# A change to a kernel

A Trainium2 kernel in raw Bass. Each change is traced through the code before it is run; then its result is given, and at the end why.

## The inputs

From the reference program:

~~~python
D_MODEL = 1024
BATCH = 1
SEQ = 1024
DEPTH = 2
DEC_BATCH = 1
DEC_SEQ = 32
PAST_LEN = 512
CHUNK = 64
QBLOCK = 128
HEAD_DIM = 64
ROPE_THETA = 10000.0
EPS = 1e-6
NEG = -1e30
A_HEADS = 4
A_KV_HEADS = 2
A_GROUP = A_HEADS // A_KV_HEADS
WINDOW = 128
B_HEADS = 4
B_SUB = HEAD_DIM // 2
C_HEADS = 4
C_NOPE = 64
C_ROPE = 32
C_QK = C_NOPE + C_ROPE
C_V = 64
C_Q_RANK = 256
C_KV_RANK = 128
M_HEADS = 4
N_MEM = 256
D_FF = 2816
CONV_W = 3
MIX_WIDTH = A_HEADS * HEAD_DIM + B_HEADS * HEAD_DIM + C_HEADS * C_V + M_HEADS * HEAD_DIM
IN_SIZES = (A_HEADS * HEAD_DIM, A_KV_HEADS * HEAD_DIM, A_KV_HEADS * HEAD_DIM,
            2 * B_HEADS * B_SUB, 2 * B_HEADS * B_SUB, B_HEADS * HEAD_DIM,
            C_Q_RANK, C_KV_RANK, C_ROPE, M_HEADS * HEAD_DIM)
IN_COLS = sum(IN_SIZES)
kernel_name = "hybrid_stream_encoder_step"
~~~

The reference program's inputs, by name, type and shape:

~~~text
x_prompt: float32 [1, 1024, 1024]
x_sample: float32 [1, 32, 1024]
cache_a_k: float32 [2, 1, 128, 2, 64]
cache_a_v: float32 [2, 1, 128, 2, 64]
cache_b_k: float32 [2, 1, 512, 8, 32]
cache_b_v: float32 [2, 1, 512, 4, 64]
cache_c_kv: float32 [2, 1, 512, 128]
cache_c_pe: float32 [2, 1, 512, 32]
cache_mem_k: float32 [2, 1, 256, 4, 64]
cache_mem_v: float32 [2, 1, 256, 4, 64]
state_conv: float32 [2, 1, 2, 5632]
mem_prompt: float32 [1, 256, 1024]
norm1_g: float32 [2, 1024]
w_in: float32 [2, 1024, 1952]
a_qn_g: float32 [2, 64]
a_kn_g: float32 [2, 64]
a_sinks: float32 [2, 4]
b_qn_g: float32 [2, 32]
b_kn_g: float32 [2, 32]
b_lambda: float32 [2, 4, 32]
b_subln_g: float32 [2, 64]
c_cq_g: float32 [2, 256]
c_ckv_g: float32 [2, 128]
c_wuq: float32 [2, 256, 384]
c_wukv: float32 [2, 128, 512]
c_qn_g: float32 [2, 96]
c_kn_g: float32 [2, 96]
m_norm_g: float32 [2, 1024]
m_wkv: float32 [2, 1024, 512]
m_qn_g: float32 [2, 64]
m_kn_g: float32 [2, 64]
w_o: float32 [2, 1024, 1024]
norm2_g: float32 [2, 1024]
f_win: float32 [2, 1024, 5632]
f_conv_w: float32 [2, 3, 5632]
f_conv_b: float32 [2, 5632]
f_wout: float32 [2, 2816, 1024]
~~~

## The kernel

This version passes the check below. Parts that the changes do not touch are left out, as marked.

~~~python
import concourse.bass as bass
from concourse import mybir
F32 = mybir.dt.float32
F32R = mybir.dt.float32r
ALU = mybir.AluOpType
ACT = mybir.ActivationFunctionType
AX = mybir.AxisListType
P = 128
DEPTH, D, SEQ, DEC, PAST = 2, 1024, 1024, 32, 512
KC = D // P
T = SEQ + DEC
PT_TILES = SEQ // P
TILES = PT_TILES + 1
# ... lines 14 to 20 left out
NMEM = 256
ROPE_COLS = 144
COL = dict(aq=0, akv=256, bq=512, bk=768, bv=1024, cq=1280, ckv=1536, mq=1696)
PW = 256
def build_program(nc, I, O, consts):
# ... lines 26 to 28 left out
    R_H = R_C + 11520
    R_X = R_H + 2 * KC * T * 4
    R_Q = R_X + KC * T * 4
    R_V = R_Q + KC * T * 4
    R_W = R_V + 13 * 256 * 4
    R_END = 229344
    names = [0]
    class Region:
        def __init__(self, start, end):
            self.at, self.end = start, end
        def take(self, name, shape, dtype=F32):
            n = 4
            for s in shape[1:]:
                n *= s
            names[0] += 1
            t = nc_alloc(f"{name}_{names[0]}", list(shape), dtype, offset=self.at)
# ... lines 45 to 50 stand in the diff
    head_mean_w = rc.take("head_mean_w", [P, P])
# ... lines 52 to 65 left out
    k_st = Region(R_X, R_Q).take("k_st", [P, 8, SEQ], F32R)
# ... lines 67 to 72 left out
    q2_hi = Region(R_Q, R_V).take("q2_hi", [P, 2, T], F32R)
# ... lines 74 to 84 stand in the diff
    o_tok_dram = nc.dram_tensor("o_tok_spill", [T, 512], F32, kind="Internal").ap()
    all_sems = []
    def sem(name):
        all_sems.append(nc.alloc_semaphore(name))
        return all_sems[-1]
    class S:
# ... lines 91 to 94 left out
        small_loaded = sem("small_loaded")
        data_loaded0 = sem("data_loaded0")
        data_loaded1 = sem("data_loaded1")
        out0 = sem("out0")
        out1 = sem("out1")
        out2 = sem("out2")
        out3 = sem("out3")
        hi_done = sem("hi_done")
        lo_done = sem("lo_done")
        z_done = sem("z_done")
        z_copied = sem("z_copied")
        sq_done = sem("sq_done")
# ... lines 107 to 112 stand in the diff
        res_out0 = sem("res_out0")
# ... lines 114 to 118 left out
        s_done = sem("s_done")
        nm_done = sem("nm_done")
        exp_done = sem("exp_done")
# ... lines 122 to 148 left out
        o_copied = sem("o_copied")
# ... lines 150 to 166 left out
    def end_of_block():
        nc.all_engine_barrier(sems_to_clear=sem_range)
    def chain(eng, sem):
        count = [0]
        def link(ins):
            count[0] += 1
            ins.then_inc(sem, 1)
            eng.wait_ge(sem, count[0])
        return link
# ... lines 176 to 184 left out
            def _(pool):
                pool.memset(ident[:, :], 0.0).then_inc(S.pool_step, 1)
                pool.wait_ge(S.pool_step, 1)
                pool.affine_select(out=ident[:, :], in_=ident[:, :], compare_op=ALU.not_equal, fill=1.0, base=0,
                                   pattern=[[-1, P]], channel_multiplier=1).then_inc(S.pool_step, 1)
            @block.sync
            def _(sp):
                sp.dma_start(x_in[:, 0:PT_TILES, :], I["x_prompt"][0].rearrange("(t p) d -> p t d", p=P)).then_inc(S.data_loaded0, 16)
                sp.dma_start(x_in[0:DEC, PT_TILES, :], I["x_sample"][0]).then_inc(S.data_loaded1, 16)
                sp.dma_start(rope[:, 0:PT_TILES, :], consts["rope"].rearrange("(t p) c -> p t c", p=P)).then_inc(S.small_loaded, 16)
                sp.dma_start(rope[0:DEC, PT_TILES, :], consts["rope"][PAST:PAST + DEC, :]).then_inc(S.small_loaded, 16)
                sp.wait_ge(S.small_loaded, 32)
# ... lines 197 to 221 left out
            def _(dve):
                dve.memset(mean_w[:, :], 1.0 / D)
                dve.memset(eps_c[:, :], EPS)
                dve.memset(head_mean_w[:, :], 0.0).then_inc(S.dve_step, 1)
                dve.wait_ge(S.dve_step, 1)
                dve.memset(head_mean_w[0:64, 0:64], 1.0 / HD)
                dve.memset(head_mean_w[64:128, 64:128], 1.0 / HD)
                add_squares(dve, sq)
# ... lines 230 to 240 left out
        def __init__(self, col0, banks, w):
            self.col0, self.banks = col0, banks
            self.root = w.take("root", [P, T])
            self.rinv = w.take("rinv", [P, T])
            self.h = w.take("h", [P, 2, T])
# ... lines 246 to 302 left out
        def sync(self, sp):
            layer, rows = self.layer, self.rows
            cw = I["f_conv_w"][layer].rearrange("j (c p) -> j c p", p=P)
            c2 = 2 * FC
            sp.dma_start(rows[2 * c2:2 * c2 + 8, 0, :], I["norm1_g"][layer].rearrange("(c p) -> c p", p=P)).then_inc(S.par_loaded, 16)
            sp.dma_start(rows[0:c2, 0, :], cw[0]).then_inc(S.par_loaded, 16)
            sp.dma_start(rows[c2:2 * c2, 0, :], cw[1]).then_inc(S.par_loaded, 16)
            sp.dma_start(rows[2 * c2 + 8:2 * c2 + 16, 0, :], I["norm2_g"][layer].rearrange("(c p) -> c p", p=P)).then_inc(S.par_loaded, 16)
            sp.dma_start(rows[2 * c2 + 16:2 * c2 + 24, 0, :], I["m_norm_g"][layer].rearrange("(c p) -> c p", p=P)).then_inc(S.par_loaded, 16)
            sp.dma_start(self.mem[:, :, :], I["mem_prompt"][0].rearrange("(t p) d -> p t d", p=P)).then_inc(S.mem_loaded, 16)
# ... lines 313 to 328 left out
        def sync_end(self, sp):
            sp.wait_ge(S.x_spilled, 16)
# ... lines 331 to 347 left out
        def tensor_rest(self, pe):
            for n in (1, 2):
                self.columns(pe, n)
# ... lines 351 to 405 left out
    class Piece:
        def __init__(self, p):
            self.product, self.zw, self.w_col, self.over_w = p["product"], p["zw"], p["w_col"], p["over_w"]
            self.copies, self.zsw, self.H, self.hd = p["copies"], p["zsw"], p["H"], p["hd"]
            self.rope_half, self.rope_first, self.rope_extra = p["rope_half"], p["rope_first"], p["rope_extra"]
            self.gain, self.cached, self.raw, self.stack, self.to = p["gain"], p["cached"], p["raw"], p["stack"], p["to"]
            self.res_out, self.v_out, self.placed = p["res_out"], p["v_out"], p["placed"]
            self.steps, self.n_el, self.computed, self.nblk, self.bw = p["steps"], p["n_el"], p["computed"], p["nblk"], p["bw"]
            self.gain_t, self.scale = None, p["scale"]
# ... lines 415 to 418 left out
        def splits(self):
            return self.stack in ("hhll", "hlhl")
# ... lines 421 to 431 stand in the diff
        r_n = max([p.n_el * nt for p in normed if p.rope_half for _, nt, _ in p.steps] +
# ... lines 433 to 439 stand in the diff
# ... lines 440 to 445 left out
# ... lines 446 to 455 stand in the diff
# ... lines 456 to 466 left out
        z_i = count(lambda p: p.computed)
# ... lines 468 to 476 left out
        w_pieces = [p for p in pieces if p.w_col is not None]
# ... lines 478 to 480 left out
        for i, p in enumerate(holders):
            if p.w_col is not None:
                if i == 0:
# ... lines 484 to 490 stand in the diff
# ... lines 491 to 516 left out
        def wait_bank(eng, x):
# ... lines 518 to 520 left out
            else:
# ... lines 522 to 530 stand in the diff
                    for kk in range(4):
                        if n:
                            sp.wait_ge(S.lo_done, 4 * (n - 1) + kk + 1)
# ... lines 534 to 545 stand in the diff
                n_v = 0
                for g, (p, s) in enumerate(G):
# ... lines 548 to 563 left out
                    if results_out(g):
                        sp.wait_ge(S.res_done, n_i[g] + 1)
                        for to, src in results_out(g):
                            sp.dma_start(to, src).then_inc(res_sem[n_i[g] % 2], 16)
# ... lines 568 to 571 left out
                for n in range(max(0, len(normed_steps) - 2), len(normed_steps)):
                    if sent(n):
# ... lines 574 to 582 stand in the diff
                    t0, nt, r = p.steps[s]
                    z = z_i[g]
# ... lines 585 to 591 stand in the diff
                                pe.wait_ge(S.data_loaded0, n_late)
                    if p.placed:
                        q, qs = p.placed(s)
# ... lines 595 to 601 stand in the diff
                            for k in range(KC):
                                if s == 0 and j == 0 and k % 2 == 0:
                                    pe.wait_ge(S.lo_done, 4 * w_pieces.index(p) + k // 2 + 1)
                                if norm and g == first_of[id(w_pieces[0])] and j == 0:
                                    norm.wait_low(pe, k)
                                pe.matmul(out, h_hi[:, k, c:c + r], w_hi[:, k, :], start=(k == 0), stop=False)
# ... lines 608 to 613 stand in the diff
# ... lines 614 to 620 left out
                    for n, (j, b, m) in enumerate(turned(g)):
# ... lines 622 to 624 left out
                        for i in range(m):
# ... lines 626 to 638 left out
                            last = pe.transpose(ps[0:p.bw, 4 + x % 4, i * P:i * P + r], src, ident[0:r, 0:r])
# ... lines 640 to 657 stand in the diff
                        act.wait_ge(w_sem[kk], 16 * (n + 1))
# ... lines 659 to 665 stand in the diff
# ... lines 666 to 669 left out
                    act.wait_ge(S.z_done, z_i[g] + 1)
# ... lines 671 to 680 stand in the diff
# ... lines 681 to 685 left out
                    act.wait_ge(S.z_copied, z_i[g] + 1)
# ... lines 687 to 702 left out
                def place(g):
                    p, s = G[g]
# ... lines 705 to 710 stand in the diff
                        if p.after:
                            src, hi, _ = after_views(g)
                            act.copy(hi, src).then_inc(S.tr_copied, 1)
# ... lines 714 to 735 left out
                for g in range(NG):
# ... lines 737 to 742 left out
                    if not early:
                        if g >= 1:
                            place(g - 1)
                        high(g)
# ... lines 747 to 754 stand in the diff
                def split(p):
                    n = w_pieces.index(p)
                    for kk in range(4):
# ... lines 758 to 764 stand in the diff
                    if p.scale is not None:
# ... lines 766 to 803 left out
                def results(g):
# ... lines 805 to 831 left out
                    else:
                        ins = dve.tensor_tensor(rg, ug, gb, ALU.mult)
# ... lines 834 to 856 left out
                for g in range(NG):
# ... lines 858 to 860 left out
                    if g >= 1:
# ... lines 862 to 869 stand in the diff
                for i, g in enumerate(steps):
# ... lines 871 to 879 left out
                    pool.wait_ge(S.z_copied, z_i[g] + 1)
# ... lines 881 to 885 left out
# ... lines 886 to 892 stand in the diff
        return [(zs, bank)]
    def frames(p_out, s_out, layer, pat="h d"):
        def f(t0, nt):
# ... lines 896 to 898 left out
# ... lines 899 to 908 stand in the diff
        es = w.take("es", [P, 2, 4])
        rden = w.take("rden", [P, 4, 4])
        osb = w.take("osb", [P, 4, 2 * P])
        one_head = tok is not None
        NJ = len(jobs)
        pv_jobs = [j for j in range(NJ) if not diff or j % 2 == 1]
        NPV = len(pv_jobs)
# ... lines 916 to 937 left out
        def n_out(p):
            return len(jobs[pv_jobs[p]]["out"])
# ... lines 940 to 950 left out
        o_sem = (S.out0, S.out1, S.out2, S.out3)
# ... lines 952 to 957 left out
        def upto(j, far):
            last = min(j + far, NJ - 1)
# ... lines 960 to 968 stand in the diff
                    if before(j):
                        pe.wait_ge(S.exp_done, before(j))
# ... lines 971 to 1033 left out
                for j in range(NJ + 1):
                    while issued <= (upto(j, 2) if j < NJ else NJ - 1):
# ... lines 1036 to 1049 stand in the diff
                    jb = jobs[j]
                    r, kn, nh = jb["rows"], jb["keys"], len(jb["heads"])
                    dve.wait_ge(S.s_done, j + 1)
# ... lines 1053 to 1109 left out
                for j in range(NJ):
# ... lines 1111 to 1114 left out
                    if p < NPV and pv_jobs[p] == j:
# ... lines 1116 to 1125 stand in the diff
                        pool.wait_ge(S.den_ready, j + 1)
# ... lines 1127 to 1134 stand in the diff
                    act.wait_ge(S.nm_done, j + 1)
                    if j >= 4:
                        if diff and j % 2 == 0:
                            act.wait_ge(S.p_ready, (j - 4) // 2 + 1)
                        else:
                            act.wait_ge(S.pt_done, first_group[sum(1 for q in pv_jobs if q <= j - 4)])
# ... lines 1141 to 1164 left out
                p = 0
# ... lines 1166 to 1171 stand in the diff
                            take_out(act, p - 2)
                        p += 1
# ... lines 1174 to 1202 stand in the diff
                kn = (t + 1) * P if prompt else PAST + DEC
# ... lines 1204 to 1231 left out
    def group_m(layer):
        norm = FirstNorm(layer)
        def mem_product(pe, t, r, out):
            for k in range(KC):
                last = pe.matmul(out, norm.mem_t[:, k, t * P:(t + 1) * P], w_mem[:, k, :], start=(k == 0), stop=(k == KC - 1))
# ... lines 1237 to 1243 stand in the diff
                  res_out=lambda t0, nt, r, rv: [(O["p_mem_k"][layer, 0, t0 * P:(t0 + 1) * P].rearrange("p h d -> p (h d)").unsqueeze(1), rv)],
                  v_out=lambda t0, nt, r: [(O["p_mem_v"][layer, 0, t0 * P:(t0 + 1) * P].rearrange("p h d -> p (h d)"), v_m[:, t0, :])]),
            piece(PAIRS, w_col=COL["mq"], copies=zs_copy, zsw=256, H=4, hd=HD, gain=I["m_qn_g"][layer], scale=HD ** -0.5,
                  stack="after", to=lambda t: (q2_hi, q2_lo, t * P)),
            piece([(0, 1, P), (1, 1, P)], H=4, hd=HD, cached=lambda s: kc[:, s, :],
                  stack="after", to=lambda t: (mk_hi, mk_lo, NMEM + t * P)),
        ], R_W2,
# ... lines 1251 to 1263 stand in the diff
            return slice(a, a + nt)
        bv = piece(PAIRS, w_col=COL["bv"], copies=lambda t0, nt, r, bank, zs: [(v_big[0:r, v_tiles(t0, nt), :], bank)],
                   v_out=lambda t0, nt, r: [(vo(t0, nt), v_big[0:r, v_tiles(t0, nt), :])])
# ... lines 1267 to 1286 stand in the diff
        def a_v_out(t0, nt, r):
# ... lines 1288 to 1298 left out
        def a_k_out(t0, nt, r, rv):
            if t0 == PT_TILES - 2:
                return [(O["p_a_k"][layer, 0].rearrange("p h d -> p (h d)"), rv[:, 1, :])]
# ... lines 1302 to 1308 stand in the diff
                  copies=lambda t0, nt, r, bank, zs: [(zs, bank[:, :, 0:128]), (v_a[0:r, v_tiles(t0, nt), :], bank[:, :, 128:256])],
                  stack="after", to=lambda t: (ak_hi, ak_lo, t * P if t < PT_TILES else SEQ + P),
# ... lines 1311 to 1325 stand in the diff
        cpe_s = late.take("cpe_s", [P, 4, 32])
        end = Region(R_END - 3072, R_END)
# ... lines 1328 to 1338 left out
        ckv = piece(PAIRS, w_col=COL["ckv"], zsw=160, copies=lambda t0, nt, r, bank, zs: [(zs, bank[:, :, 0:160])],
                    H=1, hd=128, rope_extra=True, gain=I["c_ckv_g"][layer], stack="plain", to=lambda t: (ckv_t, None, t * P),
# ... lines 1341 to 1353 left out
        pieces = [
            cq, q_up, ckv,
            keys(SINGLES[:-1], lambda t, r: ckv_t[:, t * P:t * P + r], lambda t, r: cpe_all[0:r, t, :], lambda t: t,
                 lambda s: (ckv, s // 2), lambda t: (k_st[:, 0::2, :], k_st[:, 1::2, :], t * P)),
            lat,
            keys([(t, 1, P) for t in range(4)] + [(4, 1, DEC)],
# ... lines 1360 to 1363 left out
        order = [(cq, s) for s in range(5)]
# ... lines 1365 to 1377 stand in the diff
                last = pe.matmul(ps[:, s0 + b, 0:BAND], lh, rh_[:, b * BAND:(b + 1) * BAND],
# ... lines 1379 to 1390 left out
        w_hi = w.take("w_hi", [P, 3, KC, P], F32R)
        w_lo = w.take("w_lo", [P, 3, KC, P], F32R)
        o_tok = w.take("o_tok", [P, TILES, 512])
        order = [0, 1, 6, 7, 4, 5, 2, 3]
# ... lines 1395 to 1397 left out
        w_sem = (S.w_loaded0, S.w_loaded1)
# ... lines 1399 to 1583 left out
        w_hi = w.take("w_hi", [P, 3, 1024], F32R)
        w_lo = w.take("w_lo", [P, 3, 1024], F32R)
# ... lines 1586 to 1595 left out
        w_sem = (S.w_loaded0, S.w_loaded1)
# ... lines 1597 to 1853 left out
                def multiply(i, j):
                    q = j // 2
                    dve.wait_ge(S.silu_done, 2 * i + q + 1)
                    dve.wait_ge(S.conv_done, 4 * i + j + 1)
                    if not (kind(i) == "first" and q == 0):
                        dve.wait_ge(S.act_lo, 2 * i + q)
                    dve.tensor_tensor(prod[:, 0:SEQ], cv[:, 0, 0:SEQ], cv[:, 1, 0:SEQ], ALU.mult)
                    dve.tensor_tensor(prod[:, SEQ:T], cv[:, 0, SEQ + 2:UPC - 2], cv[:, 1, SEQ + 2:UPC - 2], ALU.mult).then_inc(S.prod_done, 1)
# ... lines 1862 to 1916 left out
    def finish():
        w = Region(R_Q, R_END)
        yo = w.take("yo", [P, 2, D])
        with nc.Block() as block:
# ... lines 1921 to 1932 left out
            def _(act):
                for t in range(TILES):
                    r = tile_rows(t)
                    for g in range(2):
                        n = 2 * t + g
                        act.wait_ge(S.tr_done, n + 1)
                        if t >= 2 and g == 0:
                            act.wait_ge((S.out0, S.out1)[t % 2], 16 * (t // 2))
                        act.copy(yo[0:r, t % 2, g * 512:(g + 1) * 512], ps[0:r, n % 4, :]).then_inc(S.tr_copied, 1)
            @block.sync
            def _(sp):
                for t in range(TILES):
                    r = tile_rows(t)
                    sp.wait_ge(S.tr_copied, 2 * t + 2)
                    dst = O["y_prompt"][0, t * P:(t + 1) * P, :] if t < PT_TILES else O["y_sample"][0]
                    sp.dma_start(dst, yo[0:r, t % 2, :]).then_inc((S.out0, S.out1)[t % 2], 16)
                sp.wait_ge(S.out0, 16 * 5)
                sp.wait_ge(S.out1, 16 * 4)
# ... lines 1951 to 1959 stand in the diff
# ... lines 1960 to 1973 left out
    parts = []
# ... lines 1975 to 1982 left out
def kernel(**inputs):
# ... lines 1984 to 1988 left out
    arrays, ins, outs, consts = {}, {}, {}, {}
    for name in _INS:
        a = _np.ascontiguousarray(inputs[name])
        arrays[f"in_{name}"] = a
        ins[name] = nc.dram_tensor(f"in_{name}", a.shape, _mybir.dt.from_np(a.dtype), kind="ExternalInput").ap()
# ... lines 1994 to 1996 left out
    for name, shape in _OUTS:
        outs[name] = nc.dram_tensor(f"out_{name}", shape, _mybir.dt.float32, kind="ExternalOutput").ap()
# ... lines 1999 to 2001 left out
~~~

## The check

Each version is built for the chip and then run in the instruction-level simulator with its race detector on. The run must end, and the outputs must be finite and agree with the reference within bounds. A version can fail by a data race, a semaphore race, a deadlock, NaN or inf, wrong values, a read of memory that it has not written, or a refusal by the build. The simulator fills memory that was never written with NaN and refuses most reads of bytes that still belong to an earlier tile.

## Change 1, to the kernel above

~~~diff
--- before.py
+++ after.py
@@ -45,6 +45,17 @@
             self.at += (n + 31) // 32 * 32
             assert self.at <= self.end, (name, self.at - self.end)
             return t
+    class Regions:
+        def __init__(self, *regions):
+            self.regions = regions
+        def take(self, name, shape, dtype=F32):
+            n = 4
+            for s in shape[1:]:
+                n *= s
+            for r in self.regions:
+                if r.at + (n + 31) // 32 * 32 <= r.end:
+                    return r.take(name, shape, dtype)
+            raise AssertionError(name)
     rc = Region(R_C, R_H)
     ident = rc.take("ident", [P, P])
     mean_w = rc.take("mean_w", [P, P])
@@ -74,11 +85,15 @@
     q2_lo = Region(R_Q + 8 * T, R_V).take("q2_lo", [P, 2, T], F32R)
     v_big = Region(R_V, R_W).take("v_big", [P, 13, 256])
     sumsq = Region(R_V, R_W).take("sumsq", [P, T])
-    v_am = Region(R_W, R_END).take("v_am", [P, 10 * 128])
+    R_VAM = R_W + 47104
+    R_GAIN = R_VAM + 5120
+    v_am = Region(R_VAM, R_GAIN).take("v_am", [P, 10 * 128])
     v_a = v_am[:, :].rearrange("p (t c) -> p t c", c=128)
     v_m = v_am[:, 0:1024].rearrange("p (t c) -> p t c", c=256)
     ckv_t = Region(R_W, R_END).take("ckv_t", [P, T])
     R_W2 = R_W + 5120
+    kb_s = Region(R_W + 24576, R_END).take("kb_s", [P, 8, PAST + DEC], F32R)
+    kc_s = Region(R_W2, R_END).take("kc_s", [P, 8, PAST + DEC], F32R)
     ps = nc.alloc_psum_tensor("ps", [P, 8, 512], F32)
     x_spill = nc.dram_tensor("x_spill", [P, KC * T], F32, kind="Internal").ap()
     o_dram = nc.dram_tensor("o_spill", [KC * P, T], F32, kind="Internal").ap()
@@ -107,6 +122,8 @@
         ss_done = sem("ss_done")
         rt_done = sem("rt_done")
         dve_step = sem("dve_step")
+        att_step = sem("att_step")
+        loads_done = sem("loads_done")
         fin_done = sem("fin_done")
         tr_low = sem("tr_low")
         res_done = sem("res_done")
@@ -421,11 +438,19 @@
         @property
         def after(self):
             return self.stack in ("after", "after96")
-    def pieces_block(layer, pieces, start, loads=(), late_loads=(), norm=None, order=None, over_results=None, results_size=0):
+    class Stage:
+        def __init__(self, **parts):
+            self.sync, self.tensor, self.scalar = parts["sync"], parts["tensor"], parts["scalar"]
+            self.vector, self.gpsimd, self.hooks = parts["vector"], parts["gpsimd"], parts["hooks"]
+    def pieces_stage(layer, pieces, start, loads=(), late_loads=(), norm=None, order=None, over_results=None, results_size=0,
+                     joint=None, work=None, gains=None):
         w = Region(start, R_END)
         w_hi = w.take("w_hi", [P, KC, PW], F32R)
         w_lo = w.take("w_lo", [P, KC, PW], F32R)
+        w_raw = Region(start + KC * PW * 4, R_END).take("w_raw", [P, KC, PW])
+        w = work or w
         stage = w.take("stage", [P, 4, 2, PW])
+        z_bank = joint["z_bank"] if joint else 0
         normed = [p for p in pieces if p.normed]
         z_n = max(p.zsw * nt for p in normed for _, nt, _ in p.steps)
         e_n = max(p.n_el * nt for p in normed for _, nt, _ in p.steps)
@@ -433,7 +458,7 @@
                   [64])
         h_n = max(p.H * nt for p in normed for _, nt, _ in p.steps)
         s_n = max([p.nblk * p.bw * nt for p in pieces if p.splits for _, nt, _ in p.steps] + [0])
-        results_end = w.at + results_size
+        results_end = w.at + results_size if results_size else 0
         zs = w.take("zs", [P, 2, z_n])
         sq = w.take("sq", [P, e_n])
         u = w.take("u", [P, e_n])
@@ -446,10 +471,11 @@
         ss = w.take("ss", [P, 2, h_n])
         rt = w.take("rt", [P, 2, h_n])
         ri = w.take("ri", [P, h_n])
-        w.at = max(w.at, results_end)
+        if results_size:
+            w.at = max(w.at, results_end)
         spl = w.take("spl", [P, s_n], F32R) if s_n else None
         for p in normed:
-            p.gain_t = w.take("gain", [P, p.hd])
+            p.gain_t = (gains or w).take("gain", [P, p.hd])
         G = order or [(p, s) for p in pieces for s in range(len(p.steps))]
         NG = len(G)
         at = {(id(p), s): g for g, (p, s) in enumerate(G)}
@@ -484,7 +510,8 @@
                     start_split = p
                 else:
                     split_after[last_of[id(holders[i - 1])]] = p
-        n_small = 16 * (len(normed) + len(loads))
+        n_small = 16 * len(normed)
+        n_loads = 16 * len(loads)
         res_sem = (S.res_out0, S.res_out1)
         w_sem = (S.w_loaded0, S.w_loaded1, S.w_loaded2, S.w_loaded3)
         def results_out(g):
@@ -522,9 +549,22 @@
                 eng.wait_ge(S.tr_copied, x + 1)
         def sent(n):
             return 16 * sum(len(results_out(normed_steps[q])) for q in range(n % 2, n + 1, 2))
-        with nc.Block() as block:
-            @block.sync
-            def _(sp):
+        def first_weights(sp):
+            wv = I["w_in"][layer].rearrange("(k p) n -> p k n", p=P)[:, :, w_pieces[0].w_col:w_pieces[0].w_col + PW]
+            for kk in range(4):
+                sp.dma_start(w_raw[:, 2 * kk:2 * kk + 2, :], wv[:, 2 * kk:2 * kk + 2, :]).then_inc(w_sem[kk], 16)
+        def first_gains(sp):
+            for p in normed:
+                sp.dma_start(p.gain_t[:, :], p.gain.partition_broadcast(P)).then_inc(S.small_loaded, 16)
+        def first_high(act, kk):
+            act.wait_ge(w_sem[kk], 16)
+            act.copy(w_hi[:, 2 * kk:2 * kk + 2, :], w_raw[:, 2 * kk:2 * kk + 2, :]).then_inc(S.hi_done, 1)
+        def first_low(dve, kk):
+            dve.wait_ge(S.hi_done, kk + 1)
+            dve.tensor_tensor(w_lo[:, 2 * kk:2 * kk + 2, :], w_raw[:, 2 * kk:2 * kk + 2, :],
+                              w_hi[:, 2 * kk:2 * kk + 2, :].bitcast(F32), ALU.subtract).then_inc(S.lo_done, 1)
+        if True:
+            def sync(sp):
                 def load_weights(p):
                     n = w_pieces.index(p)
                     wv = I["w_in"][layer].rearrange("(k p) n -> p k n", p=P)[:, :, p.w_col:p.w_col + PW]
@@ -534,12 +574,10 @@
                         sp.dma_start(stage[:, kk, :, :], wv[:, 2 * kk:2 * kk + 2, :]).then_inc(w_sem[kk], 16)
                 if norm:
                     norm.sync(sp)
-                if not norm:
-                    load_weights(w_pieces[0])
-                for p in normed:
-                    sp.dma_start(p.gain_t[:, :], p.gain.partition_broadcast(P)).then_inc(S.small_loaded, 16)
+                if not joint:
+                    first_gains(sp)
                 for to, src in loads:
-                    sp.dma_start(to, src).then_inc(S.small_loaded, 16)
+                    sp.dma_start(to, src).then_inc(S.loads_done, 16)
                 if norm:
                     load_weights(w_pieces[0])
                     norm.sync_rest(sp)
@@ -574,9 +612,10 @@
                         sp.wait_ge(res_sem[n % 2], sent(n))
                 if n_small:
                     sp.wait_ge(S.small_loaded, n_small)
-            @block.tensor
-            def _(pe):
-                def multiply(g):
+                if n_loads:
+                    sp.wait_ge(S.loads_done, n_loads)
+            if True:
+                def multiply(pe, g):
                     p, s = G[g]
                     if not p.computed:
                         return
@@ -585,7 +624,7 @@
                     if z >= 2:
                         pe.wait_ge(S.z_copied, z - 1)
                     if p.w_col is None and s == 0:
-                        pe.wait_ge(S.small_loaded, n_small)
+                        pe.wait_ge(S.loads_done, n_loads)
                         if late_loads:
                             n_late = 16 * len(late_loads)
                             if g > first_of[id(w_pieces[-1])]:
@@ -595,7 +634,7 @@
                         pe.wait_ge(S.tr_copied, tr_n[at[id(q), qs] + 1])
                     for j in range(nt):
                         c = (t0 + j) * P
-                        out = ps[0:r, z % 2, j * p.zw:(j + 1) * p.zw]
+                        out = ps[0:r, z_bank + z % 2, j * p.zw:(j + 1) * p.zw]
                         if p.w_col is None:
                             last = p.product(pe, t0 + j, r, out)
                         else:
@@ -608,6 +647,7 @@
                                 pe.matmul(out, h_hi[:, k, c:c + r], w_lo[:, k, :], start=False, stop=False)
                                 last = pe.matmul(out, h_lo[:, k, c:c + r], w_hi[:, k, :], start=False, stop=(k == KC - 1))
                     last.then_inc(S.z_done, 1)
+            def tensor(pe):
                 def turn(g):
                     p, s = G[g]
                     t0, nt, r = p.steps[s]
@@ -640,18 +680,20 @@
                         last.then_inc(S.tr_done, 1)
                 if norm:
                     norm.tensor(pe)
-                for g in range(min(2, NG)):
-                    multiply(g)
-                    if norm and g == 0:
-                        norm.tensor_rest(pe)
+                if not joint:
+                    for g in range(2):
+                        multiply(pe, g)
+                        if norm and g == 0:
+                            norm.tensor_rest(pe)
                 for g in range(NG):
                     if g + 2 < NG:
-                        multiply(g + 2)
+                        multiply(pe, g + 2)
                     if norm and g == 0:
                         pe.wait_ge(S.cols_copied, 3)
+                    if joint and g == 0:
+                        pe.wait_ge(S.o_copied, joint["outs"])
                     turn(g)
-            @block.scalar
-            def _(act):
+            def scalar(act):
                 def split(p):
                     n = w_pieces.index(p)
                     for kk in range(4):
@@ -659,7 +701,7 @@
                         act.copy(w_hi[:, 2 * kk:2 * kk + 2, :], stage[:, kk, :, :]).then_inc(S.hi_done, 1)
                 if norm:
                     norm.scalar(act)
-                if start_split is not None:
+                if start_split is not None and not joint:
                     split(start_split)
                 def take(g):
                     p, s = G[g]
@@ -671,10 +713,10 @@
                     if p.normed and n >= 2:
                         act.wait_ge(S.res_done, n - 1)
                     if p.v_out is None and p.cached is None and s == 0 and p.w_col is None:
-                        act.wait_ge(S.small_loaded, n_small)
+                        act.wait_ge(S.loads_done, n_loads)
                         if late_loads and g > first_of[id(w_pieces[-1])]:
                             act.wait_ge(S.data_loaded0, 16 * len(late_loads))
-                    bank = ps[0:r, z_i[g] % 2, 0:nt * p.zw].rearrange("p (t c) -> p t c", c=p.zw)
+                    bank = ps[0:r, z_bank + z_i[g] % 2, 0:nt * p.zw].rearrange("p (t c) -> p t c", c=p.zw)
                     zv = zs[0:r, n % 2, 0:nt * p.zsw].rearrange("p (t c) -> p t c", c=p.zsw) if p.normed else None
                     for to, src in p.copies(t0, nt, r, bank, zv):
                         last = act.copy(to, src)
@@ -705,6 +747,9 @@
                     t0, nt, r = p.steps[s]
                     if norm and g == 0:
                         act.wait_ge(S.x_spilled, 16)
+                    if joint and g == 0:
+                        for q in range(4):
+                            act.wait_ge(joint["o_sem"][q], joint["sent"][q])
                     for n, (j, b, m) in enumerate(turned(g)):
                         x = tr_n[g] + n
                         act.wait_ge(S.tr_done, x + 1)
@@ -747,8 +792,7 @@
                     if g + 1 < NG:
                         root(g + 1)
                 place(NG - 1)
-            @block.vector
-            def _(dve):
+            def vector(dve):
                 link = chain(dve, S.dve_step)
                 if norm:
                     norm.vector(dve)
@@ -758,7 +802,7 @@
                         dve.wait_ge(S.hi_done, 4 * n + kk + 1)
                         dve.tensor_tensor(w_lo[:, 2 * kk:2 * kk + 2, :], stage[:, kk, :, :],
                                           w_hi[:, 2 * kk:2 * kk + 2, :].bitcast(F32), ALU.subtract).then_inc(S.lo_done, 1)
-                if start_split is not None:
+                if start_split is not None and not joint:
                     split(start_split)
                 dve.wait_ge(S.small_loaded, n_small)
                 for p in normed:
@@ -862,8 +906,7 @@
                         low_turned(g - 1)
                     low(g)
                 low_turned(NG - 1)
-            @block.gpsimd
-            def _(pool):
+            def gpsimd(pool):
                 if norm:
                     norm.pool_low(pool)
                 steps = [g for g in range(NG) if G[g][0].rope_first]
@@ -886,7 +929,8 @@
                     pool.tensor_tensor(b[:, :, 16:32], x1, sin, ALU.mult).then_inc(S.pool_step, 1)
                     pool.wait_ge(S.pool_step, i + 1)
                     pool.tensor_tensor(z[:, :, p.hd - 32:p.hd], a, b, ALU.add).then_inc(S.pre_rotated, 1)
-        end_of_block()
+        return Stage(sync=sync, tensor=tensor, scalar=scalar, vector=vector, gpsimd=gpsimd,
+                     hooks=dict(weights=first_weights, gains=first_gains, high=first_high, low=first_low, multiply=multiply))
     PAIRS = [(2 * i, 2, P) for i in range(4)] + [(PT_TILES, 1, DEC)]
     SINGLES = [(t, 1, P) for t in range(PT_TILES)] + [(PT_TILES, 1, DEC)]
     def zs_copy(t0, nt, r, bank, zs):
@@ -899,10 +943,10 @@
             o = s_out[layer, 0]
             return (o.rearrange(f"p {pat} -> p ({pat})") if pat != "c" else o).unsqueeze(1)
         return f
-    def attention_block(jobs, v_of, products, nk, start, pt_start=None, sinks=False, diff=False, tok=None):
-        w = Region(start, R_END)
-        prob = w.take("prob", [P, 4, 1024])
-        pt = (w if pt_start is None else Region(pt_start, R_END)).take("pt", [P, 2, 9, P])
+    def attention_stage(jobs, v_of, products, nk, w, prob_at=None, pt_at=None, sinks=False, diff=False, tok=None, tiles=range(TILES),
+                        nxt=None, at=3):
+        prob = (prob_at or w).take("prob", [P, 4, 1024])
+        pt = (pt_at or w).take("pt", [P, 2, 9, P])
         mx = w.take("mx", [P, 4])
         nm = w.take("nm", [P, 4, 4])
         rsum = w.take("rsum", [P, 4, 4])
@@ -960,9 +1004,12 @@
             if last + 1 < NJ and all(short(i) for i in range(j, last + 2)):
                 return last + 1
             return last
-        with nc.Block() as block:
-            @block.tensor
-            def _(pe):
+        if one_head:
+            sent = [16 * len(range(q, TILES, 4)) for q in range(4)]
+        else:
+            sent = [16 * sum(n_out(x) for x in range(q, NPV, 4)) for q in range(4)]
+        if True:
+            def tensor(pe):
                 def scores(j):
                     jb = jobs[j]
                     r, q0, k0, kn = jb["rows"], jb["q_col"], jb["k_col"], jb["keys"]
@@ -1036,14 +1083,18 @@
                         scores(issued)
                         issued += 1
                     if p < NPV and pv_jobs[p] == j - 1:
+                        if nxt and p == NPV - 1:
+                            pe.wait_ge(S.exp_done, NJ - 1)
+                            nxt.hooks["multiply"](pe, 0)
                         turn(p)
                         if p >= 1:
                             values(p - 1)
                         p += 1
+                if nxt:
+                    nxt.hooks["multiply"](pe, 1)
                 values(NPV - 1)
-            @block.vector
-            def _(dve):
-                link = chain(dve, S.dve_step)
+            def vector(dve):
+                link = chain(dve, S.att_step)
                 def slot(j):
                     return ps[0:jobs[j]["rows"], banks(j)[0]:banks(j)[-1] + 1, :].rearrange("p a b -> p (a b)")
                 def maximum(j):
@@ -1116,10 +1167,11 @@
                         p += 1
                         if p >= 4:
                             out_copy(p - 4)
+                    if nxt and 0 <= j - at < 4:
+                        nxt.hooks["low"](dve, j - at)
                 for q in range(max(0, NPV - 3), NPV):
                     out_copy(q)
-            @block.gpsimd
-            def _(pool):
+            def gpsimd(pool):
                 for j in range(NJ):
                     r, kn, nh = jobs[j]["rows"], jobs[j]["keys"], len(jobs[j]["heads"])
                     if nh > 1:
@@ -1127,8 +1179,7 @@
                         v = prob[0:r, j % 4, :].rearrange("p (h c) -> p h c", c=256)[:, :, 0:kn]
                         pool.tensor_tensor(v, v, rden[0:r, j % 2, 0:nh].unsqueeze(2).broadcast_to([r, nh, kn]),
                                            ALU.mult).then_inc(S.p_ready, 1)
-            @block.scalar
-            def _(act):
+            def scalar(act):
                 def exponent(j):
                     jb = jobs[j]
                     r, kn, nh = jb["rows"], jb["keys"], len(jb["heads"])
@@ -1166,6 +1217,8 @@
                 for j in range(NJ + 1):
                     if j + 1 < NJ:
                         exponent(j + 1)
+                    if nxt and 0 <= j - at < 4:
+                        nxt.hooks["high"](act, j - at)
                     if p < NPV and pv_jobs[p] == j - 1:
                         turned_copy(p)
                         if diff and p >= 2:
@@ -1174,29 +1227,80 @@
                 if diff:
                     for q in (NPV - 2, NPV - 1):
                         take_out(act, q)
-            @block.sync
-            def _(sp):
+            def sync(sp):
+                if nxt:
+                    nxt.hooks["gains"](sp)
+                    if one_head:
+                        sp.wait_ge(S.s_done, 8)
+                    nxt.hooks["weights"](sp)
                 if one_head:
-                    for t in range(TILES):
+                    for n, t in enumerate(tiles):
                         r = tile_rows(t)
-                        sp.wait_ge(S.o_copied, 4 * t + 4)
-                        sp.dma_start(o_tok_dram[t * P:t * P + r, tok:tok + 256], osb[0:r, t % 4, :]).then_inc(o_sem[t % 4], 16)
-                    for q in range(4):
-                        sp.wait_ge(o_sem[q], 16 * len(range(q, TILES, 4)))
+                        sp.wait_ge(S.o_copied, 4 * n + 4)
+                        sp.dma_start(o_tok_dram[t * P:t * P + r, tok:tok + 256], osb[0:r, n % 4, :]).then_inc(o_sem[n % 4], 16)
                     return
                 for p in range(NPV):
                     jb = jobs[pv_jobs[p]]
                     sp.wait_ge(S.o_copied, p + 1)
                     for (row, nrow, col, ncol, src) in jb["out"]:
                         sp.dma_start(o_dram[row:row + nrow, col:col + ncol], src(osb[:, p % 4, :])).then_inc(o_sem[p % 4], 16)
-                for q in range(min(4, NPV)):
-                    sp.wait_ge(o_sem[q], 16 * sum(n_out(x) for x in range(q, NPV, 4)))
+            def sync_end(sp):
+                for q in range(4):
+                    sp.wait_ge(o_sem[q], sent[q])
+        return Stage(sync=sync, tensor=tensor, scalar=scalar, vector=vector, gpsimd=gpsimd, hooks=dict(sync_end=sync_end))
+    def one_stage(st):
+        with nc.Block() as block:
+            @block.sync
+            def _(sp):
+                st.sync(sp)
+                if "sync_end" in st.hooks:
+                    st.hooks["sync_end"](sp)
+            @block.tensor
+            def _(pe):
+                st.tensor(pe)
+            @block.scalar
+            def _(act):
+                st.scalar(act)
+            @block.vector
+            def _(dve):
+                st.vector(dve)
+            @block.gpsimd
+            def _(pool):
+                st.gpsimd(pool)
         end_of_block()
+    def joint_stages(att, nxt):
+        with nc.Block() as block:
+            @block.sync
+            def _(sp):
+                att.sync(sp)
+                nxt.sync(sp)
+                att.hooks["sync_end"](sp)
+            @block.tensor
+            def _(pe):
+                att.tensor(pe)
+                nxt.tensor(pe)
+            @block.scalar
+            def _(act):
+                att.scalar(act)
+                nxt.scalar(act)
+            @block.vector
+            def _(dve):
+                att.vector(dve)
+                nxt.vector(dve)
+            @block.gpsimd
+            def _(pool):
+                att.gpsimd(pool)
+                nxt.gpsimd(pool)
+        end_of_block()
+    def joint_of(n_outs, z_bank, sent):
+        return dict(outs=n_outs, z_bank=z_bank, sent=sent, o_sem=(S.out0, S.out1, S.out2, S.out3))
+    FOUR_HEADS = joint_of(TILES, 2, [16 * 2 * len(range(q, TILES, 4)) for q in range(4)])
+    ONE_HEAD = joint_of(4 * TILES, 0, [16 * len(range(q, TILES, 4)) for q in range(4)])
     lower = slice(0, 64)
     upper = slice(64, P)
-    def single_jobs(n_heads, v_head, k_s):
+    def single_jobs(n_heads, v_head, k_s, tiles=range(TILES)):
         out = []
-        for t in range(TILES):
+        for t in tiles:
             for h in range(n_heads):
                 prompt = t < PT_TILES
                 r = tile_rows(t)
@@ -1237,7 +1341,7 @@
             return last
         w_mem = Region(R_W2, R_END).take("w_mem", [P, KC, 512])
         kc = Region(R_W2 + 16384, R_END).take("kc", [P, 2, 256])
-        pieces_block(layer, [
+        one_stage(pieces_stage(layer, [
             piece([(0, 1, P), (1, 1, P)], product=mem_product, over_w=True, zw=512, zsw=256, H=4, hd=HD,
                   copies=lambda t0, nt, r, bank, zs: [(zs, bank[:, :, 0:256]), (v_m[:, t0:t0 + 1, :], bank[:, :, 256:512])],
                   gain=I["m_kn_g"][layer], stack="after", to=lambda t: (mk_hi, mk_lo, t * P),
@@ -1251,13 +1355,15 @@
             loads=[(w_mem[:, :, :], I["m_wkv"][layer].rearrange("(k p) n -> p k n", p=P)),
                    (v_m[:, 2:4, :], I["cache_mem_v"][layer, 0].rearrange("(t p) h d -> p t (h d)", p=P))],
             late_loads=[(kc[:, :, :], I["cache_mem_k"][layer, 0].rearrange("(t p) h d -> p t (h d)", p=P))],
-            norm=norm)
-        attention_block(quad_jobs(768, "m"), lambda kt: v_m[:, kt, :],
-                        lambda h: [(h, 2 * h), (h, 2 * h + 1)], P, R_W2)
-    def group_b(layer):
+            norm=norm))
+    def four_head_room():
+        return dict(w=Region(R_Q + 16 * T, R_V), prob_at=Region(R_X + 9472, R_Q))
+    def attention_m(nxt):
+        return attention_stage(quad_jobs(768, "m"), lambda kt: v_m[:, kt, :],
+                               lambda h: [(h, 2 * h), (h, 2 * h + 1)], P, nxt=nxt, **four_head_room())
+    def pieces_b(layer):
         vo = frames(O["p_b_v"], O["s_b_v"], layer)
         ko = frames(O["p_b_k"], O["s_b_k"], layer)
-        k_s = Region(R_W + 24576, R_END).take("k_s", [P, 8, PAST + DEC], F32R)
         kc = Region(R_W + 16384, R_END).take("kc", [P, 4, 256])
         def v_tiles(t0, nt):
             a = t0 if t0 < PT_TILES else 12
@@ -1267,20 +1373,25 @@
         bq = piece(PAIRS, w_col=COL["bq"], copies=zs_copy, zsw=256, H=8, hd=32, rope_half=16, gain=I["b_qn_g"][layer],
                    scale=32 ** -0.5, stack="hlhl", to=lambda t: (q_st, 0, t * P))
         bk = piece(PAIRS, w_col=COL["bk"], copies=zs_copy, zsw=256, H=8, hd=32, rope_half=16, gain=I["b_kn_g"][layer],
-                   stack="hhll", to=lambda t: (k_st, 0, t * P) if t < PT_TILES else (k_s, 0, PAST),
+                   stack="hhll", to=lambda t: (k_st, 0, t * P) if t < PT_TILES else (kb_s, 0, PAST),
                    res_out=lambda t0, nt, r, rv: [(ko(t0, nt), rv)])
         cached = piece([(t, 1, P) for t in range(4)], H=8, hd=32, cached=lambda s: kc[:, s, :].rearrange("p (h d) -> p h d", d=32),
-                       stack="hhll", to=lambda t: (k_s, 0, t * P))
+                       stack="hhll", to=lambda t: (kb_s, 0, t * P))
         order = [(p, s) for p in (bq, bk) for s in range(5)]
         for s in range(4):
             order += [(bv, s), (cached, s)]
-        pieces_block(layer, [bq, bk, bv, cached], R_W, order=order + [(bv, 4)], over_results=k_s, results_size=17408,
+        return pieces_stage(layer, [bq, bk, bv, cached], R_W, order=order + [(bv, 4)], over_results=kb_s, results_size=17408,
+                     joint=FOUR_HEADS, gains=Region(R_GAIN, R_END),
                      loads=[(v_big[:, 8:12, :], I["cache_b_v"][layer, 0].rearrange("(t p) h d -> p t (h d)", p=P))],
                      late_loads=[(kc[:, :, :], I["cache_b_k"][layer, 0].rearrange("(t p) h d -> p t (h d)", p=P))])
-        attention_block(single_jobs(8, lambda h: h // 2, k_s), lambda kt: v_big[:, kt, :],
-                        lambda h: [(h, h)], P, R_W, pt_start=R_W + 24576 + 17408, diff=True, tok=0)
-    def group_a(layer):
-        kc = Region(R_W2 + 16384, R_END).take("kc", [P, P])
+    def attention_b(nxt):
+        tiles = [PT_TILES] + list(range(PT_TILES))
+        return attention_stage(single_jobs(8, lambda h: h // 2, kb_s, tiles), lambda kt: v_big[:, kt, :],
+                               lambda h: [(h, h)], P, Region(R_W, R_W + 20992), pt_at=Region(R_W + 41984, R_END), diff=True, tok=0,
+                               tiles=tiles, nxt=nxt, at=16)
+    def pieces_a(layer):
+        room = Regions(Region(R_W, R_W + 16384), Region(R_W + 20992, R_W + 24064), Region(R_W + 40960, R_VAM))
+        kc = Region(R_W + 24064, R_W + 24576).take("kc", [P, P])
         def v_tiles(t0, nt):
             a = t0 if t0 < PT_TILES else 9
             return slice(a, a + nt)
@@ -1302,7 +1413,7 @@
             if t0 == PT_TILES:
                 return [(O["s_a_k"][layer, 0, P - DEC:P].rearrange("p h d -> p (h d)"), rv[:, 0, :])]
             return []
-        pieces_block(layer, [
+        return pieces_stage(layer, [
             piece(PAIRS, w_col=COL["aq"], copies=aq_copies, zsw=256, H=4, hd=HD, rope_half=32, gain=I["a_qn_g"][layer], scale=HD ** -0.5,
                   stack="after", to=lambda t: (q2_hi, q2_lo, t * P)),
             piece(PAIRS, w_col=COL["akv"], zsw=128, H=2, hd=HD, rope_half=32, gain=I["a_kn_g"][layer],
@@ -1311,15 +1422,16 @@
                   res_out=a_k_out, v_out=a_v_out),
             piece([(0, 1, P)], H=2, hd=HD, cached=lambda s: kc[:, :],
                   stack="after", to=lambda t: (ak_hi, ak_lo, SEQ)),
-        ], R_W2,
+        ], R_W + 24576, joint=ONE_HEAD, work=room, gains=Region(R_GAIN, R_END),
             loads=[(v_a[:, 8, :], I["cache_a_v"][layer, 0].rearrange("p h d -> p (h d)"))],
             late_loads=[(kc[:, :], I["cache_a_k"][layer, 0].rearrange("p h d -> p (h d)"))])
-        attention_block(quad_jobs(0, "a"), lambda kt: v_a[:, kt, :],
-                        lambda h: [(h, 2 * (h // 2)), (h, 2 * (h // 2) + 1)], P, R_W2, sinks=True)
-    def group_c(layer):
+    def attention_a(nxt):
+        return attention_stage(quad_jobs(0, "a"), lambda kt: v_a[:, kt, :],
+                               lambda h: [(h, 2 * (h // 2)), (h, 2 * (h // 2) + 1)], P, sinks=True, nxt=nxt, **four_head_room())
+    def pieces_c(layer):
         co = frames(O["p_c_kv"], O["s_c_kv"], layer, "c")
         po = frames(O["p_c_pe"], O["s_c_pe"], layer, "c")
-        k_s = Region(R_W2, R_END).take("k_s", [P, 8, PAST + DEC], F32R)
+        k_s = kc_s
         late = Region(R_W2 + 16384 + 1024, R_END)
         w_ukv = late.take("w_ukv", [P, 512])
         lat_in = late.take("lat_in", [P, 4, P])
@@ -1365,13 +1477,15 @@
         for s in range(5):
             order += [(q_up, 2 * s), (ckv, s)] + ([(q_up, 2 * s + 1)] if s < 4 else [])
         order += [(p, s) for p in pieces[3:] for s in range(len(p.steps))]
-        pieces_block(layer, pieces, R_W2, order=order,
+        return pieces_stage(layer, pieces, R_W2, order=order, joint=FOUR_HEADS,
             loads=[(w_uq[:, :, :], I["c_wuq"][layer].rearrange("(k p) n -> p k n", p=P))],
             late_loads=[(w_ukv[:, :], I["c_wukv"][layer]),
                         (lat_in[:, :, :], I["cache_c_kv"][layer, 0].rearrange("(t p) c -> p t c", p=P)),
                         (cpe_s[:, :, :], I["cache_c_pe"][layer, 0].rearrange("(t p) c -> p t c", p=P))])
-        attention_block(single_jobs(4, lambda h: h, k_s), lambda kt: v_big[:, kt, :],
-                        lambda h: [(2 * h, 2 * h), (2 * h, 2 * h + 1), (2 * h + 1, 2 * h)], 96, R_W2 + 17408, tok=256)
+    def attention_c():
+        return attention_stage(single_jobs(4, lambda h: h, kc_s), lambda kt: v_big[:, kt, :],
+                               lambda h: [(2 * h, 2 * h), (2 * h, 2 * h + 1), (2 * h + 1, 2 * h)], 96,
+                               Region(R_W2 + 17408, R_END), tok=256)
     def dense(pe, wh, wl, kidx, first_k, last_k, rhs_hi, rhs_lo, s0):
         for n, (lh, rh_) in enumerate(((wh, rhs_hi), (wh, rhs_lo), (wl, rhs_hi))):
             for b in range(BANDS):
@@ -1951,9 +2065,13 @@
     setup()
     with nc.Fori(0, DEPTH) as layer:
         group_m(layer)
-        group_b(layer)
-        group_a(layer)
-        group_c(layer)
+        b = pieces_b(layer)
+        joint_stages(attention_m(b), b)
+        a = pieces_a(layer)
+        joint_stages(attention_b(a), a)
+        c = pieces_c(layer)
+        joint_stages(attention_a(c), c)
+        one_stage(attention_c())
         w_o_block(layer)
         ffn_block(layer)
     finish()
~~~

### Trace

1. Hunks in the diff's order.
 - `Regions` takes from the first of several ranges that fits.
 - `v_am` moves to R_W+47104..52224. `kb_s` sits at R_W+24576 and `kc_s` at R_W2.
 - Semaphores `att_step` and `loads_done` are new.
 - `pieces_block` becomes `pieces_stage`, with `w_raw`, `z_bank`, `gains` and the hooks `first_weights`, `first_gains`, `first_high`, `first_low`, `multiply`.
 - `attention_block` becomes `attention_stage`. It takes its memory from arguments, and its output waits move to `sync_end`.
 - `one_stage` and `joint_stages` build the blocks. In a joint block each engine runs the attention, then the next projection.
 - B attention visits the sample tile first.

2. Weight memory. KC*PW*4 = 8192, so `w_raw` at `start + KC * PW * 4` is exactly `w_lo`. Does the low part destroy its own source? `first_high` waits `w_sem[kk]` for 16, copies and increments `hi_done`. `first_low` waits `hi_done` for kk+1 and subtracts in place over the same elements. ACT's read is finished by then, and each element is read before its own write. Closed.

3. A's weights against live `kb_s`. `kb_s` is 8*544*4 = 17408 bytes, R_W+24576..41984. A's `w_hi` is 24576..32768 and `w_raw` 32768..40960, so both lie on it. With the sample tile first and eight heads, jobs 0..7 are the only readers of `kb_s`. SP executes `sp.wait_ge(S.s_done, 8)` before the weight loads, and `first_high` follows those loads through `w_sem`. Ordered.

4. B attention's own memory. `prob` 16384, mx 32, nm 64, rsum 64, es 32, rden 64 and osb 4096 make 20736, under 20992. `pt` is 2*9*128*4 = 9216 at 41984..51200. It overlays most of `v_am`. The early-issued `v_a[:, 8, :]` load is at 47104+4096 = 51200..51712, just past `pt`, and it also follows att.sync. The `v_a` copies come with `akv`, after `place(0)` has waited for the outputs. Closed.

5. A's working memory over `prob`. The first range holds stage 8192, zs 4096, then sq and u of 2048 each: 16384. SP reloads stage only after att.sync, whose last trip waits `o_copied` for 36. ACT's first zs write follows att.scalar, which ends with `take_out` of the last two outputs, after all PV work. DVE's work on zs needs `z_copied`. Nothing reaches `prob` early. The second range starts at 20992, clear of osb.

6. Four-head attention. Prob is R_X+9472..25856. pt and the small buffers start at R_Q+16896 and need 9216 + 4352 = 13568 of 16896 bytes. B's `place(0)` writes q_st at R_Q over osb. ACT first waits all four `o_sem` values and PE waits `o_copied` for 9 before `turn(0)`. Score and value reads precede that on PE. `low_turned` comes after the turned copies. Closed.

7. Constants. FOUR_HEADS expects 32*len(range(q,9,4)): 96, 64, 64, 64. The quad output covers 256 rows of `o_dram` from a 256-column osb slot, two transfers per job, which agrees. ONE_HEAD expects 48, 32, 32, 32 and `o_copied` 36. B has 72 jobs, and `pv_jobs` holds the odd ones, 36. These agree.

8. PSUM. Before `turn(NPV-1)` PE waits `exp_done` NJ-1 and multiplies into `z_bank`. With alternating two-bank slots, job 8 of nine is in banks 0,1, so banks 2,3 belonged to job 7, already exponentiated. With 72 jobs, job 71 is in 2,3 and banks 0,1 are free. `banks(j)` is left out, but three slots in rotation would leave the last job in 4,5, also clear. `multiply(1)` comes after the last turn. The Trainium skill makes two engines on one bank and quadrant a collision; the wait keeps earlier score readers away.

9. Can `low` deadlock with `high`? DVE at job j waits `hi_done` j-at+1. ACT gives it after `exponent(j+1)`, which needs `nm_done` j+2. That requires DVE to have issued maximum(j+1) before the hook in trip j; those lines (1111 to 1114) are left out. ACT already runs one job ahead, which suggests the DVE loop does too. ACT also needs `pt_done` for jobs up to j-3, whose turns lie earlier on PE. At B, trips 16..19 of 72 complete the four parts; for four heads trips 3..6 of 9. `multiply(0)` then finds `lo_done` 4.

10. Counters. DVE chains use `att_step` and `dve_step` separately, so both counts start at 0. `small_loaded` now counts gains only and `loads_done` the loads; PE and ACT waits moved with them, and SP waits for both at the end. With joint, `split(start_split)` is skipped, but the hooks supply the four increments, so n=1 still waits for 5..8. Closed.

11. Live `v_am` during the next stage's early writes. B's gains are at R_GAIN, above it. B's spl may cross 47104, but it is written from results that need DVE, and DVE has by then run its last `out_copy`. C's gains are loaded at the start of A attention from w, after stage, zs, sq and u, which end at 37888. The remaining buffers are left out; to collide they would have to exceed 9216 bytes, which is the whole allowance beyond the same four buffers in B's 17408-byte results area. C's `w_uq` load follows att.sync, so any overlap with `v_a` is ordered.

12. Output indices. SP now uses `n % 4` for osb; the writer's index in `take_out` is left out, so no fault follows. The total above R_GAIN depends on R_C, also left out.

13. Weighing. The riskiest new access is loading A's weights over `kb_s`, closed by `sp.wait_ge(S.s_done, 8)`. The next is the bank reuse in step 8. No printed line yields a failure. The forecast is a pass, with the residual risk in an ordering or early gain load that depends on omitted lines.

Verdict before the run: it passes the check (chance of passing: 71 in 100).

### Result

The version passed the check. It also gave the right result on a Trainium2 chip.

## Why change 1 passed

A near version read memory that it had not written, or went out of bounds:

~~~text
RuntimeError: Attempt to read data for sbuf tensor k_s_105_3243 (id: 110) accessed memory that's potentially conflicting with
  - k_s_63_1159 (line 44, 
~~~

From that version to this one:

~~~diff
--- before.py
+++ after.py
@@ -93,4 +93,6 @@
     ckv_t = Region(R_W, R_END).take("ckv_t", [P, T])
     R_W2 = R_W + 5120
+    kb_s = Region(R_W + 24576, R_END).take("kb_s", [P, 8, PAST + DEC], F32R)
+    kc_s = Region(R_W2, R_END).take("kc_s", [P, 8, PAST + DEC], F32R)
     ps = nc.alloc_psum_tensor("ps", [P, 8, 512], F32)
     x_spill = nc.dram_tensor("x_spill", [P, KC * T], F32, kind="Internal").ap()
@@ -1363,5 +1365,4 @@
         vo = frames(O["p_b_v"], O["s_b_v"], layer)
         ko = frames(O["p_b_k"], O["s_b_k"], layer)
-        k_s = Region(R_W + 24576, R_END).take("k_s", [P, 8, PAST + DEC], F32R)
         kc = Region(R_W + 16384, R_END).take("kc", [P, 4, 256])
         def v_tiles(t0, nt):
@@ -1373,19 +1374,18 @@
                    scale=32 ** -0.5, stack="hlhl", to=lambda t: (q_st, 0, t * P))
         bk = piece(PAIRS, w_col=COL["bk"], copies=zs_copy, zsw=256, H=8, hd=32, rope_half=16, gain=I["b_kn_g"][layer],
-                   stack="hhll", to=lambda t: (k_st, 0, t * P) if t < PT_TILES else (k_s, 0, PAST),
+                   stack="hhll", to=lambda t: (k_st, 0, t * P) if t < PT_TILES else (kb_s, 0, PAST),
                    res_out=lambda t0, nt, r, rv: [(ko(t0, nt), rv)])
         cached = piece([(t, 1, P) for t in range(4)], H=8, hd=32, cached=lambda s: kc[:, s, :].rearrange("p (h d) -> p h d", d=32),
-                       stack="hhll", to=lambda t: (k_s, 0, t * P))
+                       stack="hhll", to=lambda t: (kb_s, 0, t * P))
         order = [(p, s) for p in (bq, bk) for s in range(5)]
         for s in range(4):
             order += [(bv, s), (cached, s)]
-        return pieces_stage(layer, [bq, bk, bv, cached], R_W, order=order + [(bv, 4)], over_results=k_s, results_size=17408,
+        return pieces_stage(layer, [bq, bk, bv, cached], R_W, order=order + [(bv, 4)], over_results=kb_s, results_size=17408,
                      joint=FOUR_HEADS, gains=Region(R_GAIN, R_END),
                      loads=[(v_big[:, 8:12, :], I["cache_b_v"][layer, 0].rearrange("(t p) h d -> p t (h d)", p=P))],
                      late_loads=[(kc[:, :, :], I["cache_b_k"][layer, 0].rearrange("(t p) h d -> p t (h d)", p=P))])
     def attention_b(nxt):
-        k_s = Region(R_W + 24576, R_END).take("k_s", [P, 8, PAST + DEC], F32R)
         tiles = [PT_TILES] + list(range(PT_TILES))
-        return attention_stage(single_jobs(8, lambda h: h // 2, k_s, tiles), lambda kt: v_big[:, kt, :],
+        return attention_stage(single_jobs(8, lambda h: h // 2, kb_s, tiles), lambda kt: v_big[:, kt, :],
                                lambda h: [(h, h)], P, Region(R_W, R_W + 20992), pt_at=Region(R_W + 41984, R_END), diff=True, tok=0,
                                tiles=tiles, nxt=nxt, at=16)
@@ -1432,5 +1432,5 @@
         co = frames(O["p_c_kv"], O["s_c_kv"], layer, "c")
         po = frames(O["p_c_pe"], O["s_c_pe"], layer, "c")
-        k_s = Region(R_W2, R_END).take("k_s", [P, 8, PAST + DEC], F32R)
+        k_s = kc_s
         late = Region(R_W2 + 16384 + 1024, R_END)
         w_ukv = late.take("w_ukv", [P, 512])
@@ -1484,6 +1484,5 @@
                         (cpe_s[:, :, :], I["cache_c_pe"][layer, 0].rearrange("(t p) c -> p t c", p=P))])
     def attention_c():
-        k_s = Region(R_W2, R_END).take("k_s", [P, 8, PAST + DEC], F32R)
-        return attention_stage(single_jobs(4, lambda h: h, k_s), lambda kt: v_big[:, kt, :],
+        return attention_stage(single_jobs(4, lambda h: h, kc_s), lambda kt: v_big[:, kt, :],
                                lambda h: [(2 * h, 2 * h), (2 * h, 2 * h + 1), (2 * h + 1, 2 * h)], 96,
                                Region(R_W2 + 17408, R_END), tok=256)
~~~

The place that could most easily break is the sample-tile key tile, written in one function and read in another. `pieces_b` writes it (`bk` and `cached` with `to=... (kb_s, 0, ...)`) and `attention_b` reads it through `single_jobs(8, lambda h: h // 2, kb_s, tiles)`. What keeps it right is that `kb_s` is taken once, beside `kc_s`, and both functions name that one tensor; `k_s = kc_s` does the same for C.

In the near version each function ran its own `Region(...).take("k_s", ...)`. `take` adds a counter to the name and allocates a new tensor at the same offset, so the bytes matched but the tensor did not. The message shows this: a read of `k_s_105_3243` met bytes belonging to `k_s_63_1159`. Whether that pair is B's or C's is not stated; likely B's, whose attention runs first. The rule, that most reads of bytes still belonging to an earlier tile are refused, comes from the stated check and the message.

The other sharp access, A's weights landing on `kb_s` at R_W+24576..40960, is ordered by `sp.wait_ge(S.s_done, 8)` with the sample tile first in `tiles`. What the near version would do on a chip was not run.

The trace in hindsight. The forecast was right, but no step asked under which tensor name the keys are read; step 3 took `kb_s` for its bytes only, so the real risk closed unexamined. The ordering steps 2, 3 and 10 do hold. Step 5's sum of 16384 holds: `z_n` is 512 from `zsw=256` and two tiles a step, and `e_n` is 512 if `n_el`, which is left out, is H*hd. Step 11 has one slip: it puts "the same four buffers" in B's results area, but `results_end` is computed after `stage` is taken, so only zs, sq and u lie there; its 9216 bytes, 17408 less 8192, are right. Steps 8, 9, 11 and 12 rested on left-out lines (`banks(j)`, the vector loop, remaining buffers, the `take_out` index). The pass settles, in the simulator, the bank reuse and the deadlock doubt; the chip run gave the right result.

To carry over. When a change splits a block into a producing and a consuming function, check that both use one allocated tensor and not two taken at the same offset, since the simulator tracks bytes by tensor.
